# HGRN input and gate projections (gi, gg) rebuilt as a seven-product block multiplication, with DMA-accumulated weight sums and on-chip token sums

A Trainium2 kernel in Tile, reviewed for correctness before it was run.

## The reference

~~~python
import math
import jax, jax.numpy as jnp
from jax import lax
import numpy as np
D_MODEL = 1024
BATCH = 1
SEQ = 512
DEPTH = 1
CHUNK = 64
Q_BLOCK = 128
N_MEM = 256
MIX_WIDTH = D_MODEL
FOX_WIDTH = MIX_WIDTH // 2
HGRN_WIDTH = MIX_WIDTH - FOX_WIDTH
FOX_HEAD_DIM = 64
FOX_HEADS = FOX_WIDTH // FOX_HEAD_DIM
HGRN_KEY_DIM = 128
HGRN_HEADS = HGRN_WIDTH // HGRN_KEY_DIM
HGRN_VAL_DIM = HGRN_WIDTH // HGRN_HEADS
X_HEADS = 4
X_HEAD_DIM = D_MODEL // X_HEADS
D_FF = 4 * D_MODEL
EPS = 1e-6
SPLITS = (FOX_WIDTH, FOX_WIDTH, FOX_WIDTH, FOX_HEADS, HGRN_WIDTH, HGRN_WIDTH, HGRN_WIDTH, HGRN_WIDTH)
IN_COLS = sum(SPLITS)
kernel_name = "hymba_fox_hgrn2_memory_block"
def rmsnorm(x, g):
    xf = x.astype(jnp.float32)
    y = xf * lax.rsqrt(jnp.mean(xf * xf, axis=-1, keepdims=True) + EPS)
    return (y * g.astype(jnp.float32)).astype(x.dtype)
def fox_attention(q, k, v, log_f):
    b_, h_, s_, d_ = q.shape
    nb = s_ // Q_BLOCK
    scale = 1.0 / math.sqrt(d_)
    F = jnp.cumsum(log_f, axis=-1)
    qb = q.reshape(b_, h_, nb, Q_BLOCK, d_).transpose(2, 0, 1, 3, 4)
    Fb = F.reshape(b_, h_, nb, Q_BLOCK).transpose(2, 0, 1, 3)
    pos = jnp.arange(s_, dtype=jnp.int32).reshape(nb, Q_BLOCK)
    key_pos = jnp.arange(s_, dtype=jnp.int32)
    def block(args):
        qi, Fi, pi = args
        s = jnp.einsum('bhqd,bhkd->bhqk', qi, k).astype(jnp.float32) * scale
        s = s + Fi[..., None] - F[:, :, None, :]
        mask = pi[:, None] >= key_pos[None, :]
        s = jnp.where(mask, s, -jnp.inf)
        p = jax.nn.softmax(s, axis=-1)
        return jnp.einsum('bhqk,bhkd->bhqd', p.astype(v.dtype), v)
    out = lax.map(block, (qb, Fb, pos))
    return out.transpose(1, 2, 0, 3, 4).reshape(b_, h_, s_, d_)
def hgrn2_chunkwise(q, f_logit, i, lb):
    b_, s_, _ = q.shape
    n_c = s_ // CHUNK
    def heads(t, d):
        return t.astype(jnp.float32).reshape(b_, n_c, CHUNK, HGRN_HEADS, d).transpose(1, 0, 3, 2, 4)
    lbh = lb.astype(jnp.float32).reshape(HGRN_HEADS, 1, HGRN_KEY_DIM)
    f = lbh + (1.0 - lbh) * jax.nn.sigmoid(heads(f_logit, HGRN_KEY_DIM))
    kk = 1.0 - f
    g = jnp.log(f)
    qq = jax.nn.silu(heads(q, HGRN_KEY_DIM))
    ii = heads(i, HGRN_VAL_DIM)
    causal = jnp.tril(jnp.ones((CHUNK, CHUNK), dtype=bool))
    def step(state, inp):
        qc, kc, ic, gc = inp
        bcum = jnp.cumsum(gc, axis=2)
        diff = bcum[:, :, :, None, :] - bcum[:, :, None, :, :]
        decay = jnp.exp(jnp.where(causal[:, :, None], diff, -jnp.inf))
        attn = jnp.einsum('bhtd,bhsd,bhtsd->bhts', qc, kc, decay)
        intra = jnp.einsum('bhts,bhsv->bhtv', attn, ic)
        inter = jnp.einsum('bhtd,bhdv->bhtv', qc * jnp.exp(bcum), state)
        b_last = bcum[:, :, -1]
        k_dec = kc * jnp.exp(b_last[:, :, None, :] - bcum)
        new_state = jnp.exp(b_last)[..., None] * state + jnp.einsum('bhsd,bhsv->bhdv', k_dec, ic)
        return new_state, intra + inter
    s0 = jnp.zeros((b_, HGRN_HEADS, HGRN_KEY_DIM, HGRN_VAL_DIM), jnp.float32)
    _, outs = lax.scan(step, s0, (qq, kk, ii, g))
    return outs.transpose(1, 0, 3, 2, 4).reshape(b_, s_, HGRN_HEADS, HGRN_VAL_DIM)
def memory_cross_attention(h, mem_n, w_q, w_kv, w_o):
    b_, s_, _ = h.shape
    m_ = mem_n.shape[1]
    q = (h @ w_q).reshape(b_, s_, X_HEADS, X_HEAD_DIM)
    kv = mem_n @ w_kv
    k, v = jnp.split(kv, 2, axis=-1)
    k = k.reshape(b_, m_, X_HEADS, X_HEAD_DIM)
    v = v.reshape(b_, m_, X_HEADS, X_HEAD_DIM)
    s = jnp.einsum('bshd,bmhd->bhsm', q, k).astype(jnp.float32) / math.sqrt(X_HEAD_DIM)
    p = jax.nn.softmax(s, axis=-1)
    o = jnp.einsum('bhsm,bmhd->bshd', p.astype(v.dtype), v).reshape(b_, s_, D_MODEL)
    return o @ w_o
def setup_inputs(seed: int = 0) -> dict:
    key = jax.random.key(seed)
    ks = jax.random.split(key, 20)
    nrm = lambda k, shape, s: jax.random.normal(k, shape, jnp.float32) * s
    gain = lambda k, shape: 1.0 + 0.02 * jax.random.normal(k, shape, jnp.float32)
    return {
        "x": nrm(ks[0], (BATCH, SEQ, D_MODEL), 1.0),
        "mem": nrm(ks[1], (BATCH, N_MEM, D_MODEL), 1.0),
        "norm_mix_g": gain(ks[2], (DEPTH, D_MODEL)),
        "w_in": nrm(ks[3], (DEPTH, D_MODEL, IN_COLS), D_MODEL ** -0.5),
        "fox_f_bias": 1.0 + 0.1 * jax.random.normal(ks[4], (DEPTH, FOX_HEADS), jnp.float32),
        "hgrn_lb_logits": nrm(ks[5], (DEPTH + 1, HGRN_WIDTH), 0.1),
        "hgrn_norm_g": gain(ks[6], (DEPTH, HGRN_VAL_DIM)),
        "w_out": nrm(ks[7], (DEPTH, MIX_WIDTH, D_MODEL), MIX_WIDTH ** -0.5),
        "norm_x_g": gain(ks[8], (DEPTH, D_MODEL)),
        "norm_mem_g": gain(ks[9], (DEPTH, D_MODEL)),
        "w_xq": nrm(ks[10], (DEPTH, D_MODEL, D_MODEL), D_MODEL ** -0.5),
        "w_xkv": nrm(ks[11], (DEPTH, D_MODEL, 2 * D_MODEL), D_MODEL ** -0.5),
        "w_xo": nrm(ks[12], (DEPTH, D_MODEL, D_MODEL), D_MODEL ** -0.5),
        "norm_ff_g": gain(ks[13], (DEPTH, D_MODEL)),
        "w1": nrm(ks[14], (DEPTH, D_MODEL, D_FF), D_MODEL ** -0.5),
        "w2": nrm(ks[15], (DEPTH, D_FF, D_MODEL), D_FF ** -0.5),
        "final_norm_g": gain(ks[16], (D_MODEL,)),
    }
def reference(x, mem, norm_mix_g, w_in, fox_f_bias, hgrn_lb_logits, hgrn_norm_g, w_out,
              norm_x_g, norm_mem_g, w_xq, w_xkv, w_xo, norm_ff_g, w1, w2, final_norm_g):
    b_, s_, _ = x.shape
    lbs = jnp.cumsum(jax.nn.softmax(hgrn_lb_logits.astype(jnp.float32), axis=0), axis=0)
    split_idx = list(np.cumsum(SPLITS)[:-1])
    h = x
    for l in range(DEPTH):
        hn = rmsnorm(h, norm_mix_g[l])
        proj = hn @ w_in[l]
        fq, fk, fv, ff, gq, gf, gi, gg = jnp.split(proj, split_idx, axis=-1)
        to_heads = lambda t: t.reshape(b_, s_, FOX_HEADS, FOX_HEAD_DIM).transpose(0, 2, 1, 3)
        log_f = jax.nn.log_sigmoid((ff + fox_f_bias[l]).astype(jnp.float32)).transpose(0, 2, 1)
        fox_out = fox_attention(to_heads(fq), to_heads(fk), to_heads(fv), log_f)
        fox_out = fox_out.transpose(0, 2, 1, 3).reshape(b_, s_, FOX_WIDTH)
        rec = hgrn2_chunkwise(gq, gf, gi, lbs[l])
        rec = rmsnorm(rec, hgrn_norm_g[l]) * jax.nn.silu(
            gg.astype(jnp.float32).reshape(b_, s_, HGRN_HEADS, HGRN_VAL_DIM))
        rec = rec.reshape(b_, s_, HGRN_WIDTH).astype(h.dtype)
        h = h + jnp.concatenate([fox_out, rec], axis=-1) @ w_out[l]
        mem_n = rmsnorm(mem, norm_mem_g[l])
        h = h + memory_cross_attention(rmsnorm(h, norm_x_g[l]), mem_n, w_xq[l], w_xkv[l], w_xo[l])
        u = rmsnorm(h, norm_ff_g[l]) @ w1[l]
        h = h + jnp.square(jax.nn.relu(u)) @ w2[l]
    return rmsnorm(h, final_norm_g)
_drawn_inputs = setup_inputs
def setup_inputs(seed=0):
    import zlib
    import numpy as np
    out = dict(_drawn_inputs(seed))
    spreads = {}
    factors = {'norm_mix_g': 3.644,
     'fox_f_bias': 2.781,
     'hgrn_lb_logits': 8.0,
     'hgrn_norm_g': 6.769,
     'norm_x_g': 8.0,
     'norm_mem_g': 8.0,
     'norm_ff_g': 11.574,
     'final_norm_g': 8.212}
    for name, (base, spread) in spreads.items():
        noise = np.random.default_rng([zlib.crc32(name.encode()), seed]).standard_normal(out[name].shape)
        drawn = base * np.exp(spread * noise) if base else spread * noise
        out[name] = __import__('jax').numpy.asarray(drawn.astype(out[name].dtype))
    for name, factor in factors.items():
        out[name] = (out[name] * factor).astype(out[name].dtype)
    return out
~~~

## The kernel before

This version passed the check below.

Parts that the change does not touch are left out, as marked.

~~~python
from collections import deque
from contextlib import ExitStack, nullcontext
import concourse.bass as bass
import concourse.tile as tile
from concourse import mybir
from concourse._compat import with_exitstack
from concourse.masks import make_identity
F32 = mybir.dt.float32
R = mybir.dt.float32r
U8 = mybir.dt.uint8
AF = mybir.ActivationFunctionType
ALU = mybir.AluOpType
AX = mybir.AxisListType
P = 128
S = 512
NT = S // P
D = 1024
KC = D // P
M = 256
WT = 256
FH = 8
FD = 64
DFF = 4096
HG = 512
EPS = 1e-6
H1, H2, B0 = 1.0, 1.6, 3.0
GF = 5
WARM, WARM2 = 7, 4
P1, P2, P3, P4, PW = 20, 20, 20, 10, -20
MT, NF = 3, 2
F1, F2, F3, F4, B1 = 1.6, 2.7, 1.5, 1.0, 2.0
FX = (4.4, 4.4, 5.4, 5.4), (3.3, 3.9, 4.5, 5.1)
X1, X2, X3, X4 = 1.5, 2.0, 1.5, 2.0
NEG = -3.0e38
SEVEN = (1, 2, 3, 4, 5, 6, 7)
RAWS, HB, LOADS = 5, 4, 8
COPIES = {7: 2, 16: 1, 17: 0, 21: 1}
PACE = (183.0, 4.7), (306.0, 11.5)
@with_exitstack
def emit(
    ctx: ExitStack,
    tc: tile.TileContext,
    x: bass.AP,
    mem: bass.AP,
    norm_mix_g: bass.AP,
    w_in: bass.AP,
    fox_f_bias: bass.AP,
    hgrn_lb_logits: bass.AP,
    hgrn_norm_g: bass.AP,
    w_out: bass.AP,
# ... lines 51 to 60 left out
):
    nc = tc.nc
    te, ve, ac, gp = nc.tensor, nc.vector, nc.scalar, nc.gpsimd
    x, mem, w_in, w_out = x[0], mem[0], w_in[0], w_out[0]
    w_xq, w_xkv, w_xo, w1, w2 = w_xq[0], w_xkv[0], w_xo[0], w1[0], w2[0]
    out = out[0]
    cp = ctx.enter_context(tc.tile_pool(name="cp", bufs=1))
    wrp = ctx.enter_context(tc.tile_pool(name="wrp", bufs=2))
    whp = ctx.enter_context(tc.tile_pool(name="whp", bufs=4))
    wlp = ctx.enter_context(tc.tile_pool(name="wlp", bufs=4))
    ap_ = ctx.enter_context(tc.tile_pool(name="ap", bufs=4))
    s4p = ctx.enter_context(tc.tile_pool(name="s4p", bufs=12))
    k4p = ctx.enter_context(tc.tile_pool(name="k4p", bufs=4))
    q2p = ctx.enter_context(tc.tile_pool(name="q2p", bufs=4))
    t4p = ctx.enter_context(tc.tile_pool(name="t4p", bufs=1))
    t2p = ctx.enter_context(tc.tile_pool(name="t2p", bufs=10))
    s3p = ctx.enter_context(tc.tile_pool(name="s3p", bufs=3))
    smp = ctx.enter_context(tc.tile_pool(name="smp", bufs=16))
    drp = ctx.enter_context(tc.tile_pool(name="drp", bufs=1, space=bass.MemoryType.DRAM))
    mmp = ctx.enter_context(tc.tile_pool(name="mmp", bufs=3, space=bass.MemoryType.PSUM))
    pvp = ctx.enter_context(tc.tile_pool(name="pvp", bufs=1, space=bass.MemoryType.PSUM))
    scp = ctx.enter_context(tc.tile_pool(name="scp", bufs=2, space=bass.MemoryType.PSUM))
    trp = ctx.enter_context(tc.tile_pool(name="trp", bufs=2, space=bass.MemoryType.PSUM))
    def act_tile(name):
        return ap_.tile([P, KC, S], R, tag="act", name=name)
    def s4(shape, name, dt=F32):
        return s4p.tile([P] + shape, dt, tag="s4", name=name)
    def k4(shape, name, dt=F32):
        return k4p.tile([P] + shape, dt, tag="k4", name=name)
    def q2(name):
        return q2p.tile([P, S], R, tag="q2", name=name)
    def t4(name):
        return t4p.tile([P, D], F32, tag="t4", name=name)
    def t2(name, dt=F32, shape=(S,)):
        return t2p.tile([P] + list(shape), dt, tag="t2", name=name)
    def sm(n, name):
        if n > 8:
            return s3p.tile([P, n], F32, tag="s3", name=name, padded_shape=[P, 32])
        return smp.tile([P, n], F32, tag="sm", name=name, padded_shape=[P, 8])
    def mm(name, shape=(S,)):
        return mmp.tile([P] + list(shape), F32, tag="mm", name=name)
    def pvt(name):
        return pvp.tile([P, S], F32, tag="pv", name=name)
    def sc(name, shape=(S,)):
        return scp.tile([P] + list(shape), F32, tag="sc", name=name)
    def tr(name, shape=(S,)):
        return trp.tile([P] + list(shape), F32, tag="tr", name=name)
    def f(a):
        return a.bitcast(F32)
    def panel(w, n0):
        return [(slice(0, WT), w[:, n0 : n0 + WT].rearrange("(k p) n -> p k n", p=P))]
    def wide(w, *n0s):
        n = S // len(n0s)
        return [
            [(slice(i * n, (i + 1) * n), w[k0 * P : (k0 + 4) * P, n0 : n0 + n].rearrange("(k p) n -> p k n", p=P)) for i, n0 in enumerate(n0s)]
            for k0 in (0, 4)
        ]
    specs = []
    for n0 in (2056, 2312, 1544, 1800, 2568):
        specs.append(panel(w_in, n0))
    specs += wide(w_in, 3080)
    specs += wide(w_in, 2824, 1024)
    specs[4].append((slice(WT, WT + FH), w_in[:, 1536:1544].rearrange("(k p) n -> p k n", p=P)))
    def pair(p):
        return [
            (slice(0, P), w_in[:, p * P : (p + 1) * P].rearrange("(k p) n -> p k n", p=P)),
            (slice(P, 2 * P), w_in[:, 512 + p * P : 512 + (p + 1) * P].rearrange("(k p) n -> p k n", p=P)),
        ]
    specs += [pair(0), pair(1), panel(w_in, 1024 + WT), pair(2), *wide(w_xkv, D), pair(3), *wide(w_xkv, D + S)]
    LATE = len(specs)
    for j in range(4):
        specs.append(panel(w_xkv, j * WT))
    for w in (w_out, w_xq, w_xo):
        for j in range(4):
            specs.append(panel(w, j * WT))
    NG = DFF // HG
    stream = []
    state = {"used": 0, "halves": 0}
    copies, copied = deque(), set()
    UW, UK = WT + FH, KC // 2
    def new_parts(shape, name):
        pad = [P, UK * (UW + FH)]
        hi = whp.tile([P, shape[0] * shape[1]], R, tag="wh", name=f"wh{name}", padded_shape=pad)
        lo = wlp.tile([P, shape[0] * shape[1]], R, tag="wl", name=f"wl{name}", padded_shape=pad)
        return [t.rearrange("p (k n) -> p k n", k=shape[0]) for t in (hi, lo)]
    def split_of(hi, lo, raw):
        def split(what="hl"):
            at = None
            if "h" in what:
                at = ac.activation(hi, raw, AF.Copy)
            if "v" in what:
                ve.tensor_copy(hi, raw)
            if "l" in what:
                at_lo = ve.tensor_tensor(lo, raw, f(hi), ALU.subtract)
                return at or at_lo
            return at
        return split
    def load_unit(name, spec, ks, parts=1, between=None):
        nw = max(sl.stop for sl, _ in spec)
        uk = ks.stop - ks.start
        hi, lo = new_parts([uk, nw], name)
        state["halves"] += 1
        if len(stream) >= LATE and state["halves"] % 3 == 0:
            raw_ = t4(f"wr{name}")
        else:
            raw_ = wrp.tile([P, uk * nw], F32, tag="wr", name=f"wr{name}", padded_shape=[P, UK * UW])
# ... lines 167 to 169 left out
        for q in range(parts):
            qs, src_ks = slice(q * nk, (q + 1) * nk), slice(ks.start + q * nk, ks.start + (q + 1) * nk)
            for sl, src in spec:
                nc.sync.dma_start(raw_[:, qs, sl], src[:, src_ks, :])
# ... lines 174 to 180 left out
    def load_next(parts=2, between=None):
# ... lines 182 to 192 left out
        return splits
    def next_panel():
        while len(stream) < min(state["used"] + 2, len(specs)):
            for split in load_next():
# ... lines 197 to 201 left out
    def chunk(t, k, sl):
# ... lines 203 to 205 left out
        return t[:, k, sl]
    def gemm_fm(ps, wt, col, ahi, alo, n=S, order=range(KC), begun=False):
        whi, wlo = wt
        sl = slice(col, col + P)
        for n_, k in enumerate(order):
# ... lines 211 to 215 left out
            yield presum.tick(3 * n / 2400, at)
    def gemm_tm(ps, wt, ahi, alo, tb, nk=KC):
        whi, wlo = wt
        sl = slice(tb * P, (tb + 1) * P)
        for k in range(nk):
# ... lines 221 to 226 left out
            yield presum.tick(3 * n / 2400, at)
    def gemm_wide(pss, ahi, alo, done):
        for half in range(2):
            whi, wlo = next_panel()
# ... lines 231 to 275 left out
    ident = cp.tile([P, P], F32, name="ident")
    make_identity(nc, ident)
    xt = ap_.tile([P, NT, D], F32, tag="act", name="xt")
    gmr = t2("gmr", F32, (P,))[0:KC, :]
    ac.dma_start(gmr, norm_mix_g[0].rearrange("(k p) -> k p", p=P))
    def load_x(g, n=WT):
        gs = slice(g, g + n)
        nc.sync.dma_start(xt[:, :, gs], x[:, gs].rearrange("(t p) n -> p t n", p=P))
# ... lines 284 to 290 left out
    ve.memset(zero, 0.0)
    act0 = sm(1, "act0")
    ac.activation(act0, zero[:, 0:1], AF.Identity)
    first = load_next(4, more_x)
    rows = t2("rows", F32, (P,))[0:33, :]
    for r, src in ((0, norm_x_g), (8, norm_mem_g), (16, norm_ff_g)):
        nc.sync.dma_start(rows[r : r + 8, :], src[0].rearrange("(k p) -> k p", p=P))
    nc.sync.dma_start(rows[24:25, :], hgrn_norm_g)
    nc.sync.dma_start(rows[25:33, :], hgrn_lb_logits.rearrange("r (k p) -> (r k) p", p=P))
    warm = pvt("warm")
    for _ in range(WARM):
        te.matmul(warm, zero[:, 0:P], zero, start=True, stop=True)
    mhalf = cp.tile([P, 8], F32, name="mhalf")
    ve.memset(mhalf, -0.5)
    ones = cp.tile([P, 1], F32, name="ones")
    ve.memset(ones, 1.0)
    def rstd_of(ms, n, name, r=None):
        e = sm(n, name + "e")
        gp.tensor_scalar(e, ms, 1.0, EPS, op0=ALU.mult, op1=ALU.add)
        if r is None:
            r = sm(n, name)
        gp.tensor_tensor(r, e, mhalf[:, 0:n], op=ALU.pow)
        return r
    def norm_rows(t, name):
        ms = sm(2, name + "m")
        for i in range(2):
            junk = t2(f"{name}j{i}")
# ... lines 318 to 322 left out
    mku = cp.tile([P, 2, 6, 32], U8, name="mku")
    for half in range(2):
        mkf = t2(f"mkf{half}", F32, (6, 64))
        gp.memset(mkf, 1.0)
        for li, m in enumerate(mlev[:-1]):
            v = mkf[:, li, :].rearrange("p (b m) -> p b m", m=m)
            nb = 64 // m
            o = half * m
            gp.affine_select(out=v, in_=v, compare_op=ALU.is_ge, fill=0.0, base=-o, pattern=[[-2 * m, nb], [0, m]], channel_multiplier=1)
            gp.affine_select(out=v, in_=v, compare_op=ALU.is_ge, fill=0.0, base=o + m - 1, pattern=[[2 * m, nb], [0, m]], channel_multiplier=-1)
        gp.tensor_tensor(mkf[:, :, 0:32], mkf[:, :, 0:32], mkf[:, :, 32:64], op=ALU.add)
        gp.tensor_copy(mku[:, half], mkf[:, :, 0:32])
    id64 = cp.tile([P, 64], F32, name="id64")
    gp.tensor_tensor(id64, ident[:, 0:64], ident[:, 64:128], op=ALU.add)
    tri = cp.tile([P, 2, P], F32, name="tri")
    gp.memset(tri, 1.0)
    gp.affine_select(out=tri[:, 0, :], in_=tri[:, 0, :], compare_op=ALU.is_ge, fill=0.0, base=0, pattern=[[1, P]], channel_multiplier=-1)
    hn_hi, hn_lo = act_tile("hn_hi"), act_tile("hn_lo")
    xTd = drp.tile([4, P, 2, S], F32, name="xTd")
    SUMS = {"5": ("00", "01"), "7": ("01", "11"), "6": ("11", "5")}
    def block1(g, rc):
        r, c = int(rc[0]), int(rc[1])
        n0 = g * HG + c * WT
        return w1[r * S : (r + 1) * S, n0 : n0 + WT].rearrange("(k p) n -> p k n", p=P)
    def block2(g, rc):
        r, c = int(rc[0]), int(rc[1])
        k0 = g * HG + r * 2 * P
        return w2[k0 : k0 + 2 * P, c * S : (c + 1) * S].rearrange("(k p) n -> p k n", p=P)
    wsum = {}
    def sum_jobs(kind, g):
        block, shape = (block1, [P, UK, WT]) if kind == "u" else (block2, [P, 2, S])
        for name in SUMS:
            wsum[kind, g, name] = drp.tile(shape, F32, name=f"ws{kind}{g}{name}")
        def first(name):
            dma = nc.sync.dma_start(wsum[kind, g, name], block(g, SUMS[name][0]))
            copied.add((kind, g, name))
            return dma
        def sums():
            for name, (_, b) in SUMS.items():
                while (kind, g, name) not in copied:
                    copies.popleft()()
                src = wsum[kind, g, b] if b in SUMS else block(g, b)
                more = {"max_dma_last_dim": 2048} if b in SUMS else {}
                yield gp.dma_start(wsum[kind, g, name], src, accum_op=ALU.add, **more)
        return [lambda name=name: first(name) for name in SUMS], sums()
    class Presum:
        def __init__(self):
            self.jobs, self.spent, self.next, self.at = deque(), 0.0, PACE[0][0], None
        def emit(self):
            while self.jobs:
                dma = next(self.jobs[0], None)
                if dma is None:
                    self.jobs.popleft()
                    continue
                sync = mybir.DependencyInfo(mybir.DependencyClass.Sync, mybir.DependencyReason.DATA)
                tc.add_manual_dep(dma.ins, self.at.ins.name, sync, reason="presum")
                if self.spent >= PACE[-1][0]:
                    tc.keep_in_program_order(dma)
                if len(self.jobs) > 1:
                    self.jobs[0], self.jobs[1] = self.jobs[1], self.jobs[0]
                return dma
        def tick(self, us, at):
            self.spent, self.at = self.spent + us, at
            while self.jobs and self.spent >= self.next:
                gap = next(gap for begin, gap in reversed(PACE) if self.next >= begin)
                if gap is None:
                    self.next = min(begin for begin, _ in PACE if begin > self.next)
                    continue
                self.emit()
                self.next += gap
            return us
    presum = Presum()
    sets = []
    for g in range(DFF // HG):
        if g + 1 in SEVEN:
            sets.append(sum_jobs("u", g + 1))
        sets.append(sum_jobs("d", g))
    for i in range(0, len(sets), 2):
        for some in zip(*(c for c, _ in sets[i : i + 2])):
            copies.extend(some)
    presum.jobs.extend(j for _, j in sets)
    park = {}
    ms0 = sm(NT, "ms0")
    gv = cp.tile([P, 33], F32, name="gv")
    lmx, lden = sm(4, "lmx"), sm(4, "lden")
    le = cp.tile([P, 2, 4], F32, name="le")
    lb, oml = cp.tile([P, 4], F32, name="lb"), cp.tile([P, 4], F32, name="oml")
    xps = {}
    def x_T(c):
        xps[c] = (tr, sc, pvt)[(0, 0, 1, 1, 2, 0, 0, 1)[c]](f"xn{c}")
        for tb in range(NT):
            te.transpose(xps[c][:, tb * P : (tb + 1) * P], xt[:, tb, c * P : (c + 1) * P], ident)
    def x_hi(c):
        ac.activation(hn_hi[:, c, :], xps[c], AF.Identity, scale=g_mix[:, c : c + 1])
    def x_lo(c):
        ve.scalar_tensor_tensor(hn_lo[:, c, :], xps[c], g_mix[:, c : c + 1], f(hn_hi[:, c, :]), op0=ALU.mult, op1=ALU.subtract)
    def x_park(c):
        part, new_ = c // 2, c // 2 not in park
        if new_:
            park[part] = s4([2, S], f"xT{part}")
        dst = park[part][:, c % 2, :]
        if c % 2 == 0:
            ac.activation(dst, xps[c], AF.Copy)
        else:
            ve.tensor_copy(dst, xps[c])
        if not new_:
            gp.dma_start(xTd[part], park[part])
    def x_sq(tb):
        junk = s4([D], f"x0j{tb}")
        if tb < 2:
            ac.activation(junk, xt[:, tb, :], AF.Square, scale=1.0 / 32.0, accum_out=ms0[:, tb : tb + 1])
        else:
            ve.tensor_tensor_reduce(out=junk, in0=xt[:, tb, :], in1=xt[:, tb, :], scale=1.0 / D, scalar=0.0, op0=ALU.mult, op1=ALU.add, accum_out=ms0[:, tb : tb + 1])
    gmp = pvt("gmp")[:, 0:KC]
    te.transpose(gmp, gmr, ident[0:KC, 0:KC])
    g_mix = cp.tile([P, KC], F32, name="g_mix")
    with tc.manual_schedule(engines={mybir.EngineType.Activation, mybir.EngineType.DVE}):
        ve.tensor_copy(g_mix, gmp)
        x_T(0)
        warm = mm("warm2")
        for _ in range(WARM2):
            te.matmul(warm, zero[:, 0:P], zero, start=True, stop=True)
        first[0]("v")
        x_hi(0)
        x_lo(0)
        first[0]("l")
        wt0 = stream[0]
        state["used"] = 1
        gfps = [mm(f"gf{i}") for i in range(2)]
        def first_rows(w, a, start):
            for i in range(2):
                te.matmul(gfps[i], chunk(w, 0, slice(i * P, (i + 1) * P)), a[:, 0, :], start=start, stop=False)
        first_rows(wt0[0], hn_hi, True)
        x_T(1)
        x_hi(1)
        x_lo(1)
        first_rows(wt0[0], hn_lo, False)
        first_rows(wt0[1], hn_hi, False)
        gfg = [gemm_fm(gfps[i], wt0, i * P, hn_hi, hn_lo, order=range(1, KC), begun=True) for i in range(2)]
        second = []
        def l_soft():
# ... lines 464 to 466 left out
            ve.tensor_tensor(lmx, gv[:, 25:29], gv[:, 29:33], ALU.max)
            ve.tensor_tensor(le, gv[:, 25:33].rearrange("p (r k) -> p r k", r=2), lmx.unsqueeze(1).to_broadcast([P, 2, 4]), ALU.subtract)
            ac.activation(le, le, AF.Exp)
            ve.tensor_tensor(lden, le[:, 0, :], le[:, 1, :], ALU.add)
# ... lines 471 to 473 left out
        jobs = (
            (first[1],),
            (lambda: x_park(0), lambda: x_park(1), first[2]),
            (first[3], lambda: second.extend(load_next())),
            (lambda: x_sq(0), lambda: x_park(3)),
            (lambda: x_park(2), lambda: second[0]("h"), lambda: x_sq(2)),
# ... lines 480 to 498 left out
        gfps.append(mm("gf2"))
        gf2 = gemm_fm(gfps[2], wt1, 0, hn_hi, hn_lo)
        for _ in range(GF):
            next(gf2)
        r0t = cp.tile([P, 2, NT], F32, name="r0")
        r0, r16 = r0t[:, 0, :], r0t[:, 1, :]
        rstd_of(ms0, NT, "r0", r0)
        fb = cp.tile([P, FH], F32, name="fb")
        gp.tensor_copy(fb[:, 0:NT], r0)
        gp.dma_start(fb, fox_f_bias[0].partition_broadcast(P))
        pb = sc("rbc")
        for tb in range(NT):
            te.matmul(pb[:, tb * P : (tb + 1) * P], r0[:, tb : tb + 1].to_broadcast([P, P]), ident, start=True, stop=True)
        rbc = cp.tile([P, S], F32, name="rbc")
        ve.tensor_copy(rbc, pb)
        run_now(gf2)
        gfps.append(mm("gf3"))
        gf3 = gemm_fm(gfps[3], wt1, P, hn_hi, hn_lo)
        Fg, Mv, Sa, Ag = [], [], [], []
        for hp in range(2):
            Fg.append(s4([2, S], f"F{hp}"))
            Mv.append(s4([2, S], f"mov{hp}"))
            Sa.append(s4([2, S], f"sta{hp}"))
        def kt_(h):
            return (Sa, Mv)[h % 2][h // 2][:, h % 2, :]
# ... lines 524 to 529 left out
        def forget(h):
            F_ = Fg[h // 2][:, h % 2, :]
            ac.activation(F_, sg[h], AF.Identity, scale=oml[:, h : h + 1], bias=lb[:, h : h + 1])
            ac.activation(kt_(h), F_, AF.Identity, scale=-1.0, bias=1.0)
        x_park(4)
        x_park(6)
        gate(0)
        gate(1)
        x_park(5)
        third[0]()
        third[1]()
        run_now(gf3)
        gate(2)
        for h in range(3):
            forget(h)
    g_x, g_mem, g_ff, g_h = gv[:, 0:8], gv[:, 8:16], gv[:, 16:24], gv[:, 24:25]
    gate(3)
    forget(3)
    for hp in range(2):
        wt = next_panel()
        for j in range(2):
            h = 2 * hp + j
            ps = mm(f"gq{h}")
            run_now(gemm_fm(ps, wt, j * P, hn_hi, hn_lo))
            ve.tensor_tensor(qt_(h), ps, rbc, ALU.mult)
            ac.activation(qt_(h), qt_(h), AF.Silu)
    def proj_tm(dst, n0, func, name):
        wt = next_panel()
        for tp in range(2):
            ps = mm(f"{name}{n0}{tp}", (2, WT))
            for j in range(2):
                yield from gemm_tm(ps[:, j, :], wt, hn_hi, hn_lo, 2 * tp + j)
            for j in range(2):
                tb = 2 * tp + j
                ac.activation(dst(tb, n0), ps[:, j, :], func, scale=r0[:, tb : tb + 1])
    def proj_wide(dsts, func, name):
        pss = [mm(f"{name}{tb}") for tb in range(NT - 1)] + [pvt(f"{name}3")]
        n = S // len(dsts)
        def done(tb, ps):
            for i, dst in enumerate(dsts):
                ac.activation(dst(tb), ps[:, i * n : (i + 1) * n], func, scale=r0[:, tb : tb + 1])
        yield from gemm_wide(pss, hn_hi, hn_lo, done)
    iv = [s4([2, S], f"iv{t}") for t in range(2)]
    gg = []
    fvt = []
    z = sm(32, "z")
    z3 = z.rearrange("p (t h) -> p t h", h=FH)
    def proj_if():
        wt = next_panel()
        for tb in range(NT):
            ps = mm(f"gi0{tb}", (WT + FH,))
            yield from gemm_tm(ps, wt, hn_hi, hn_lo, tb)
            ac.activation(iv[tb // 2][:, tb % 2, 0:WT], ps[:, 0:WT], AF.Identity, scale=r0[:, tb : tb + 1])
            ve.scalar_tensor_tensor(z3[:, tb, :], ps[:, WT : WT + FH], r0[:, tb : tb + 1], fb, op0=ALU.mult, op1=ALU.add)
    def new(lst, name):
        lst.extend((k4 if name == "gg" else s4)([2, S], f"{name}{t}") for t in range(2))
        return
        yield
    fill.add(proj_if(), "ff")
    fill.add(new(gg, "gg"))
    fill.add(proj_wide([lambda tb: gg[tb // 2][:, tb % 2, :]], AF.Silu, "gg"), "gg")
    def new_fv():
        t = s4([NT, WT], f"fv{len(fvt)}")
        fvt.append(t)
        return lambda tb, n0=0: t[:, tb, :]
    def proj_iv():
        yield from proj_wide([lambda tb: iv[tb // 2][:, tb % 2, WT:S], new_fv()], AF.Identity, "gi")
    fill.add(proj_iv(), "iv")
    Ac = []
    for hp in range(2):
        Ac.append(t2(f"Ac{hp}", F32, (8, 64)))
        dgs = []
        for h in (2 * hp, 2 * hp + 1):
            dgs.append(sc(f"dg{h}", (4, 64)))
            for c in range(NT):
                for o in (0, 64):
                    cs = slice(c * P + o, c * P + o + 64)
                    te.matmul(dgs[-1][o : o + 64, c, :], kt_(h)[:, cs], qt_(h)[:, cs], start=True, stop=True)
        for j in range(2):
            h = 2 * hp + j
            ve.tensor_tensor(Ac[hp][:, 4 * j : 4 * j + 4, :], dgs[j], id64.unsqueeze(1).to_broadcast([P, 4, 64]), ALU.mult)
            gp.tensor_tensor(qt_(h), qt_(h), Fg[hp][:, j, :], op=ALU.mult)
        fill.run(2 * F1)
    Ft = cp.tile([P, NT, FH], F32, name="Ft")
    Fd = drp.tile([FH, S], F32, name="Fd")
    pre, lf = sm(32, "pre"), sm(32, "lf")
    def gates():
        za = sm(32, "za")
        ac.activation(za, z, AF.Abs)
        ac.activation(za, za, AF.Exp, scale=-1.0)
        ac.activation(za, za, AF.Ln, bias=1.0)
        ve.scalar_tensor_tensor(lf, z, 0.0, za, op0=ALU.min, op1=ALU.subtract)
        ve.tensor_copy(pre[:, 0:8], lf[:, 0:8])
        for tb in range(1, NT - 1):
            b8 = slice(tb * FH, (tb + 1) * FH)
            ve.tensor_tensor(pre[:, b8], pre[:, (tb - 1) * FH : tb * FH], lf[:, b8], ALU.add)
    def gate_sums():
        pF = tr("pF", (32,))
        te.matmul(pF, tri[:, 0, :], lf, start=True, stop=False)
        te.matmul(pF[:, FH:32], tri[:, 1, :], pre[:, 0:24], start=False, stop=True)
        ve.tensor_copy(Ft, pF.rearrange("p (t h) -> p t h", h=FH))
    def gate_rows():
# ... lines 632 to 639 left out
    def mixes(m):
        out_ = []
        for hp in range(2):
            mix = t2(f"mix{hp}{m}", F32, (NT, P))
            mv_ = halves(mix.rearrange("p c t -> p (c t)"), m)
            ac.activation(mv_[:, :, 0, :], halves(kt_(2 * hp), m)[:, :, 0, :], AF.Copy)
            ac.activation(mv_[:, :, 1, :], halves(qt_(2 * hp + 1), m)[:, :, 1, :], AF.Copy)
            out_.append(mix)
        return out_
    mixed = mixes(mlev[0])
    for li, m in enumerate(mlev):
# ... lines 651 to 658 left out
        for hp in range(2):
            M_ = Mv[hp]
# ... lines 661 to 668 left out
        for hp, ps in enumerate(lvs):
            F_ = Fg[hp]
# ... lines 671 to 677 left out
            else:
                A_ = s4([8, P], f"A{hp}")
# ... lines 680 to 699 left out
    def keys_behind():
        if 1 in at_k and 1 in at_step:
            order_only = mybir.DependencyInfo(mybir.DependencyClass.NoSync, mybir.DependencyReason.DATA)
            tc.add_manual_dep(at_k[1].ins, at_step[1].ins.name, order_only, reason="first step first")
    def fox_proj(p):
        wt = next_panel()
        fq[p] = [q2(f"q{p}{j}") for j in range(2)]
        ts = t4(f"qk{p}")
        ps = mm(f"pq{p}")
        yield from gemm_fm(ps, wt, 0, hn_hi, hn_lo)
        t = ts[:, 0:S]
        ve.scalar_tensor_tensor(t, ps, 0.125, rbc, op0=ALU.mult, op1=ALU.mult)
        for j in range(2):
            r, r2 = slice(64 * j, 64 * j + 64), slice(64 - 64 * j, 128 - 64 * j)
            ac.activation(fq[p][j][r, :], t[r, :], AF.Copy)
            ve.tensor_tensor(fq[p][j][r2, :], t[r, :], f(fq[p][j][r, :]), ALU.subtract)
        kh, kl = k4([2, S], f"kh{p}", R), k4([2, S], f"kl{p}", R)
        fk[p] = (kh, kl)
        for j in range(2):
            gp.memset(f(kl[64 - 64 * j : 128 - 64 * j, j, :]), 0.0)
        ps = mm(f"pk{p}")
        yield from gemm_fm(ps, wt, P, hn_hi, hn_lo)
        t = ts[:, S:D]
        at_k[p] = ve.tensor_tensor(t, ps, rbc, ALU.mult)
        keys_behind()
        for j in range(2):
            r, r2 = slice(64 * j, 64 * j + 64), slice(64 - 64 * j, 128 - 64 * j)
            ac.activation(kh[r, j, :], t[r, :], AF.Copy)
            ac.activation(kh[r2, j, :], t[r, :], AF.Copy)
            ve.tensor_tensor(kl[r, j, :], t[r, :], f(kh[r, j, :]), ALU.subtract)
    fill.add(fox_proj(0), "proj0")
    fill.until("gg")
    act1 = sm(1, "act1")
    ac.activation(act1, gg[1][:, 1, S - 1 :], AF.Exp, scale=0.0)
    fill.run(F3)
    for hp in range(2):
        pa = tr(f"pa{hp}", (NT, P))
        for c in range(NT):
            te.transpose(pa[:, c, :], Ag[hp][:, 4 + c, :], ident)
        ac.activation(Ag[hp][:, 4:8, :], pa, AF.Copy)
        fill.run(F4)
    fill.add(fox_proj(1), "proj1")
    fF = {}
    def fox_rows(p):
        for h in (2 * p, 2 * p + 1):
            fF[h] = t2(f"nF{h}")
            gp.dma_start(fF[h], Fd[h, :].partition_broadcast(P))
    mt = []
    def load_mem(t):
        m_ = s4([D], f"mt{t}")
        gp.dma_start(m_, mem[t * P : (t + 1) * P, :])
        norm_rows(m_, f"m{t}")
        mt.append(m_)
    load_mem(0)
    mx_hi, mx_lo = act_tile("mx_hi"), act_tile("mx_lo")
    St = None
    pending = None
    def to_mix(c, rec):
        cs = slice(c * P, (c + 1) * P)
        pr = tr(f"pr{c}", (4, P))
        for h in range(4):
            te.transpose(pr[:, h, :], rec[:, h, :], ident)
        ac.activation(mx_hi[:, 4:8, cs], pr, AF.Identity, scale=g_h)
        ve.scalar_tensor_tensor(mx_lo[:, 4:8, cs], pr, g_h, f(mx_hi[:, 4:8, cs]), op0=ALU.mult, op1=ALU.subtract)
    def k_T(c):
        pk = tr(f"pk{c}", (4, P))
        for h in range(4):
# ... lines 767 to 770 left out
        else:
            ac.activation(kts[c], pk, AF.Copy)
    kts = {}
    k_T(0)
    fill.run(F4)
    fill.until("iv")
    for c in range(NT):
        cs = slice(c * P, (c + 1) * P)
        it = iv[c // 2][:, c % 2, :].rearrange("p (h v) -> p h v", v=P)
        gt = gg[c // 2][:, c % 2, :].rearrange("p (h v) -> p h v", v=P)
        po = sc(f"po{c}", (4, P))
        for h in range(4):
            te.matmul(po[:, h, :], Ag[h // 2][:, (h % 2) * 4 + c, :], it[:, h, :], start=True, stop=c == 0)
            if c > 0:
                te.matmul(po[:, h, :], qt_(h)[:, cs], St[:, h, :], start=False, stop=True)
        if c < NT - 1:
            pst = sc(f"pst{c}", (4, P))
            for h in range(4):
                te.matmul(pst[:, h, :], kts[c][:, h, :], it[:, h, :], start=True, stop=True)
            if c < NT - 2:
                k_T(c + 1)
# ... lines 792 to 831 left out
    def mem_v(j):
# ... lines 833 to 835 left out
        js = slice(j * S, (j + 1) * S)
        def done(t, ps):
            ac.activation(xvh[t][:, js], ps, AF.Copy)
            ve.tensor_tensor(xvl[t][:, js], ps, f(xvh[t][:, js]), ALU.subtract)
# ... lines 840 to 1123 left out
    HS = S // 2
    units, raws, copyY, unit_q = {}, {}, {}, deque()
    sqs, comb, hbs = {}, {}, {}
    PRODUCTS = ("1", "5", "6", "2", "7", "3", "4")
    SPLITS = ("1", "6", "5", "2", "7", "3", "4")
    CLOSING = ("1", "5", "6", "2", "3", "7", "4")
    FIRST = ("1", "2", "5", "6", "7", "3", "4")
    QUAD = {"1": "00", "2": "10", "3": "11"}
    raw_n = [0]
    def raw_tile(name):
# ... lines 1134 to 1136 left out
        if raw_n[0] % RAWS in (0, 2):
            return wrp.tile([P, D], F32, tag="wr", name=f"wr{name}", padded_shape=[P, UK * UW])
        return s4([D], f"wr{name}")
    load_q = deque()
    def add_unit(key, shape):
# ... lines 1142 to 1145 left out
        def load():
# ... lines 1147 to 1158 left out
            if (kind, g) == ("u", 1):
                tc.keep_in_program_order(dma)
                order_only = mybir.DependencyInfo(mybir.DependencyClass.NoSync, mybir.DependencyReason.DATA)
                tc.add_manual_dep(dma.ins, first_dma[-1].ins.name, order_only, reason="first group first")
            box.append(raw)
        def prep():
# ... lines 1165 to 1168 left out
            with ahead(0 if late else PW):
                split = split_of(unit[0], unit[1], box[0])()
                if late:
                    order_only = mybir.DependencyInfo(mybir.DependencyClass.NoSync, mybir.DependencyReason.DATA)
                    tc.add_manual_dep(split.ins, copyY[g].ins.name, order_only, reason="copy first")
# ... lines 1174 to 1179 left out
    def add_first(part):
        name = f"u0{part}"
        rc = {"1": "00", "2": "10", "5": "01", "6": "11"}.get(part)
        def load():
# ... lines 1184 to 1188 left out
            if rc[1] == "0":
                raw = wrp.tile([P, D], F32, tag="wr", name=f"wr{name}", padded_shape=[P, UK * UW])
# ... lines 1191 to 1197 left out
    at_w4 = []
    def split_first(part, what="hl"):
        if "h" in what:
            unit_q.popleft()
            units["u", 0, part] = new_parts([UK, WT], f"u0{part}")
        raw = block_sum[part] if part in block_sum else blk[{"1": "00", "2": "10", "3": "11"}[part]]
        return split_of(*units["u", 0, part], raw)(what)
    def first_sum(part, a, b):
        t = a if part == "7" else s4([UK, WT], f"wr0{part}")
        tc.keep_in_program_order(ve.tensor_tensor(t, a, b, ALU.add))
# ... lines 1208 to 1215 left out
    def unit(*key):
# ... lines 1217 to 1230 left out
        return got
    def square(ps, out_, sign=1.0):
        ac.activation(out_, ps, AF.Relu, scale=sign)
        ac.activation(out_, out_, AF.Square)
# ... lines 1235 to 1302 left out
    def x_blocks():
        def part(t, k, h):
            return t[:, k * UK : (k + 1) * UK, h * HS : (h + 1) * HS]
        for n, b in (("1", (0, 0)), ("2", (1, 0)), ("4", (1, 1))):
# ... lines 1307 to 1309 left out
        for i, n in enumerate("5637"):
            xsum[n] = tuple(t[:, i * UK : (i + 1) * UK, :] for t in (xs_hi, xs_lo))
    def x_hi_of(n, ks=slice(0, UK)):
        ac.activation(xsum[n][0][:, ks, :], xd[n][:, ks, :], AF.Copy, scale=-1.0 if n == "6" else 1.0)
    def x_parts(n):
# ... lines 1315 to 1336 left out
    def behind_w4(at, n):
        order_only = mybir.DependencyInfo(mybir.DependencyClass.NoSync, mybir.DependencyReason.DATA)
        tc.add_manual_dep(at.ins, at_w4[n].ins.name, order_only, reason="first group first")
# ... lines 1340 to 1351 left out
    def hidden_ahead(key, n, within=None):
        used = hb_order.index(key)
        for k in hb_order[used : used + n]:
            if k not in hbs and k[0] in comb and (within is None or k[0] in within):
                hidden_part(*k)
    def add_to(ps, rows, half, t, sign):
        a = acc[2 * rows + t][:, half * S : (half + 1) * S]
        if sign > 0:
            return ve.tensor_tensor(a, ps, a, ALU.add)
        return ve.scalar_tensor_tensor(a, ps, -1.0, a, op0=ALU.mult, op1=ALU.add)
    PLAN = {
# ... lines 1363 to 1370 left out
    def mlp_down(gs):
        end = gs[-1] == NG - 1
        banks = {}
        for name in CLOSING if end else PRODUCTS:
# ... lines 1375 to 1379 left out
            for g, t in [(g, t) for t in range(2) for g in gs] if rows_first else [(g, t) for g in gs for t in range(2)]:
# ... lines 1381 to 1401 left out
                for rows, half, sign in goes:
                    at = add_to(ps, rows, half, t, sign)
                    if rows_first and t == 0:
                        order_only = mybir.DependencyInfo(mybir.DependencyClass.NoSync, mybir.DependencyReason.DATA)
                        tc.add_manual_dep(at.ins, at_lo[0].ins.name, order_only, reason="last low half first")
# ... lines 1407 to 1412 left out
    def last_product(gs, banks):
# ... lines 1414 to 1423 left out
        with tc.manual_schedule(engines={mybir.EngineType.Activation, mybir.EngineType.DVE}):
# ... lines 1425 to 1429 left out
            for tb, (half, o, r_) in enumerate(deferred):
# ... lines 1431 to 1433 left out
                tc.add_manual_dep(at.ins, at_u0[0].ins.name, order_only, reason="product 4 first")
# ... lines 1435 to 1468 left out
    def dma_a(queue, tb, o):
        cs = fin[tb][1]
        queue.dma_start(out[rows_(tb), cs], o[:, cs])
    def scale_b(tb, half, o, r, src=None):
        cs = slice(half * S, (half + 1) * S)
        src = acc[tb][:, cs] if src is None else src
        return ve.scalar_tensor_tensor(o[:, cs], src, r, gfin[half], op0=ALU.mult, op1=ALU.mult)
    FINAL = (("2", 0), ("7", 1), ("3", 0))
# ... lines 1477 to 1524 left out
    gfin = [q2p.tile([P, S], F32, tag="q2", name=f"gfin{i}") for i in range(2)]
# ... lines 1526 to 1572 left out
    e2 = cp.tile([P, NT], F32, name="e2")
    eps3 = cp.tile([P, NT], F32, name="eps3")
# ... lines 1575 to 1605 left out
_INS = ['x', 'mem', 'norm_mix_g', 'w_in', 'fox_f_bias', 'hgrn_lb_logits', 'hgrn_norm_g', 'w_out', 'norm_x_g', 'norm_mem_g', 'w_xq', 'w_xkv', 'w_xo', 'norm_ff_g', 'w1', 'w2', 'final_norm_g']
_OUTS = [((1, 512, 1024), 'float32')]
def kernel(**inputs):
# ... lines 1609 to 1615 left out
    for name in _INS:
        a = _np.ascontiguousarray(inputs[name])
        arrays[f"in_{name}_dram"] = a
        args.append(nc.dram_tensor(f"in_{name}_dram", a.shape, _mybir.dt.from_np(a.dtype), kind="ExternalInput").ap())
    for i, (shape, dtype) in enumerate(_OUTS):
        dt = _mybir.dt.from_np(_np.dtype(dtype))
        args.append(nc.dram_tensor(f"out_{i}_dram", shape, dt, kind="ExternalOutput").ap())
# ... lines 1623 to 1628 left out
~~~

## The change

The gi and gg columns of `w_in` (2568 to 3592) are computed as a 2×2 block product with seven half-size multiplications instead of eight, which shortens TensorE work. Weight sums are formed in DRAM by a copy followed by accumulating DMAs. Token differences are formed from the transposed x, which now stays on chip in `park`, and are split into hi/lo parts kept in `mx_hi` and `mx_lo` until the mixer needs those tiles. The first fv panel moves next to the forget-gate columns, and the copy schedule and presum pacing are shifted to match.

~~~diff
--- before.py
+++ after.py
@@ -33,10 +33,10 @@
 X1, X2, X3, X4 = 1.5, 2.0, 1.5, 2.0
 NEG = -3.0e38
 SEVEN = (1, 2, 3, 4, 5, 6, 7)
 RAWS, HB, LOADS = 5, 4, 8
-COPIES = {7: 2, 16: 1, 17: 0, 21: 1}
-PACE = (183.0, 4.7), (306.0, 11.5)
+COPIES = {2: 2, 4: 0, 10: 2, 19: 1, 20: 0, 24: 1}
+PACE = (178.0, 4.7), (301.0, 11.5)
 @with_exitstack
 def emit(
     ctx: ExitStack,
     tc: tile.TileContext,
@@ -115,12 +115,18 @@
             [(slice(i * n, (i + 1) * n), w[k0 * P : (k0 + 4) * P, n0 : n0 + n].rearrange("(k p) n -> p k n", p=P)) for i, n0 in enumerate(n0s)]
             for k0 in (0, 4)
         ]
     specs = []
-    for n0 in (2056, 2312, 1544, 1800, 2568):
+    for n0 in (2056, 2312, 1544, 1800, 1024):
         specs.append(panel(w_in, n0))
-    specs += wide(w_in, 3080)
-    specs += wide(w_in, 2824, 1024)
+    GSUMS = {"5": ("00", "01"), "7": ("01", "11"), "6": ("11", "5"), "4": ("10", "6")}
+    GORDER = ("1", "5", "6", "3", "7", "2", "4")
+    def block0(rc):
+        r, c = int(rc[0]), int(rc[1])
+        return w_in[r * S : (r + 1) * S, 2568 + c * S : 2568 + (c + 1) * S].rearrange("(k p) n -> p k n", p=P)
+    gsum = {name: drp.tile([P, 4, S], F32, name=f"wsg{name}") for name in GSUMS}
+    for name in GORDER:
+        specs.append([(slice(0, S), gsum[name] if name in GSUMS else block0({"1": "00", "2": "10", "3": "11"}[name]))])
     specs[4].append((slice(WT, WT + FH), w_in[:, 1536:1544].rearrange("(k p) n -> p k n", p=P)))
     def pair(p):
         return [
             (slice(0, P), w_in[:, p * P : (p + 1) * P].rearrange("(k p) n -> p k n", p=P)),
@@ -336,8 +342,10 @@
     gp.tensor_tensor(id64, ident[:, 0:64], ident[:, 64:128], op=ALU.add)
     tri = cp.tile([P, 2, P], F32, name="tri")
     gp.memset(tri, 1.0)
     gp.affine_select(out=tri[:, 0, :], in_=tri[:, 0, :], compare_op=ALU.is_ge, fill=0.0, base=0, pattern=[[1, P]], channel_multiplier=-1)
+    park = ap_.tile([P, KC, S], F32, tag="act", name="park")
+    parked = set()
     hn_hi, hn_lo = act_tile("hn_hi"), act_tile("hn_lo")
     xTd = drp.tile([4, P, 2, S], F32, name="xTd")
     SUMS = {"5": ("00", "01"), "7": ("01", "11"), "6": ("11", "5")}
     def block1(g, rc):
@@ -392,17 +400,24 @@
                 self.next += gap
             return us
     presum = Presum()
     sets = []
+    for name, (a, _) in GSUMS.items():
+        for ks in (slice(0, 2), slice(2, 4)):
+            copies.append(lambda name=name, a=a, ks=ks: nc.sync.dma_start(gsum[name][:, ks, :], block0(a)[:, ks, :]))
+    def gate_sums_w():
+        for name, (_, b) in GSUMS.items():
+            for ks in (slice(0, 2), slice(2, 4)):
+                src, more = (gsum[b][:, ks, :], {"max_dma_last_dim": 2048}) if b in GSUMS else (block0(b)[:, ks, :], {})
+                tc.keep_in_program_order(gp.dma_start(gsum[name][:, ks, :], src, accum_op=ALU.add, **more))
     for g in range(DFF // HG):
         if g + 1 in SEVEN:
             sets.append(sum_jobs("u", g + 1))
         sets.append(sum_jobs("d", g))
     for i in range(0, len(sets), 2):
         for some in zip(*(c for c, _ in sets[i : i + 2])):
             copies.extend(some)
     presum.jobs.extend(j for _, j in sets)
-    park = {}
     ms0 = sm(NT, "ms0")
     gv = cp.tile([P, 33], F32, name="gv")
     lmx, lden = sm(4, "lmx"), sm(4, "lden")
     le = cp.tile([P, 2, 4], F32, name="le")
@@ -416,18 +431,16 @@
         ac.activation(hn_hi[:, c, :], xps[c], AF.Identity, scale=g_mix[:, c : c + 1])
     def x_lo(c):
         ve.scalar_tensor_tensor(hn_lo[:, c, :], xps[c], g_mix[:, c : c + 1], f(hn_hi[:, c, :]), op0=ALU.mult, op1=ALU.subtract)
     def x_park(c):
-        part, new_ = c // 2, c // 2 not in park
-        if new_:
-            park[part] = s4([2, S], f"xT{part}")
-        dst = park[part][:, c % 2, :]
+        part, dst = c // 2, park[:, c, :]
         if c % 2 == 0:
             ac.activation(dst, xps[c], AF.Copy)
         else:
             ve.tensor_copy(dst, xps[c])
-        if not new_:
-            gp.dma_start(xTd[part], park[part])
+        parked.add(c)
+        if c ^ 1 in parked:
+            gp.dma_start(xTd[part], park[:, 2 * part : 2 * part + 2, :])
     def x_sq(tb):
         junk = s4([D], f"x0j{tb}")
         if tb < 2:
             ac.activation(junk, xt[:, tb, :], AF.Square, scale=1.0 / 32.0, accum_out=ms0[:, tb : tb + 1])
@@ -544,10 +557,41 @@
             forget(h)
     g_x, g_mem, g_ff, g_h = gv[:, 0:8], gv[:, 8:16], gv[:, 16:24], gv[:, 24:25]
     gate(3)
     forget(3)
+    mx_hi = act_tile("mx_hi")
+    nr0 = sm(NT, "nr0")
+    ve.tensor_scalar(nr0, r0, -1.0, None, op0=ALU.mult)
+    hsum, hdif = {}, {}
+    h1, h2 = slice(0, WT), slice(WT, S)
+    def token_sums():
+        for c in range(KC):
+            ac.activation(park[:, c, :], park[:, c, :], AF.Identity, scale=g_mix[:, c : c + 1])
+        A1a, A2a, A1b, A2b = (park[:, ks, h] for ks in (slice(0, 4), slice(4, 8)) for h in (h1, h2))
+        for name in "5637":
+            hdif[name] = k4([4, WT], f"hd{name}")
+        ve.tensor_tensor(hdif["5"], A2b, A2a, ALU.subtract)
+        ve.tensor_tensor(hdif["6"], hdif["5"], A1a, ALU.add)
+        ve.tensor_tensor(hdif["3"], hdif["6"], A1b, ALU.subtract)
+        ve.tensor_tensor(hdif["7"], A1a, A2a, ALU.subtract)
+    def token_parts():
+        hs = [t.rearrange("p k (h n) -> p (k h) n", h=2) for t in (mx_hi, mx_lo)]
+        for i, name in enumerate("5637"):
+            hi, lo = hsum[name] = [t[:, 4 * i : 4 * i + 4, :] for t in hs]
+            sign = -1.0 if name == "6" else 1.0
+            ac.activation(hi, hdif[name], AF.Copy, scale=sign)
+            ve.scalar_tensor_tensor(lo, hdif[name], sign, f(hi), op0=ALU.mult, op1=ALU.subtract)
+        for name, ks, h in (("1", slice(0, 4), h1), ("2", slice(4, 8), h1), ("4", slice(4, 8), h2)):
+            hsum[name] = hn_hi[:, ks, h], hn_lo[:, ks, h]
     for hp in range(2):
         wt = next_panel()
+        if hp == 0:
+            assert len(copied) == 0 and len(stream) > 3
+            gate_sums_w()
+        if hp == 1:
+            token_sums()
+            mx_lo = act_tile("mx_lo")
+            token_parts()
         for j in range(2):
             h = 2 * hp + j
             ps = mm(f"gq{h}")
             run_now(gemm_fm(ps, wt, j * P, hn_hi, hn_lo))
@@ -573,29 +617,66 @@
     gg = []
     fvt = []
     z = sm(32, "z")
     z3 = z.rearrange("p (t h) -> p t h", h=FH)
-    def proj_if():
+    def proj_ff():
         wt = next_panel()
+        dst = new_fv()
         for tb in range(NT):
             ps = mm(f"gi0{tb}", (WT + FH,))
             yield from gemm_tm(ps, wt, hn_hi, hn_lo, tb)
-            ac.activation(iv[tb // 2][:, tb % 2, 0:WT], ps[:, 0:WT], AF.Identity, scale=r0[:, tb : tb + 1])
+            ac.activation(dst(tb), ps[:, 0:WT], AF.Identity, scale=r0[:, tb : tb + 1])
             ve.scalar_tensor_tensor(z3[:, tb, :], ps[:, WT : WT + FH], r0[:, tb : tb + 1], fb, op0=ALU.mult, op1=ALU.add)
     def new(lst, name):
         lst.extend((k4 if name == "gg" else s4)([2, S], f"{name}{t}") for t in range(2))
         return
         yield
-    fill.add(proj_if(), "ff")
-    fill.add(new(gg, "gg"))
-    fill.add(proj_wide([lambda tb: gg[tb // 2][:, tb % 2, :]], AF.Silu, "gg"), "gg")
     def new_fv():
         t = s4([NT, WT], f"fv{len(fvt)}")
         fvt.append(t)
         return lambda tb, n0=0: t[:, tb, :]
-    def proj_iv():
-        yield from proj_wide([lambda tb: iv[tb // 2][:, tb % 2, WT:S], new_fv()], AF.Identity, "gi")
-    fill.add(proj_iv(), "iv")
+    U, W = [], []
+    def seven(names):
+        def tok(ts, tb):
+            return ts[tb // 2][:, tb % 2, :]
+        def done(name, t, ps):
+            if name == "1":
+                ac.activation(tok(iv, t), ps, AF.Identity, scale=r0[:, t : t + 1])
+            elif name == "2":
+                ve.scalar_tensor_tensor(tok(iv, t), ps, r0[:, t : t + 1], tok(iv, t), op0=ALU.mult, op1=ALU.add)
+            elif name == "4":
+                ac.activation(tok(iv, 2 + t), ps, AF.Identity, scale=r0[:, 2 + t : 3 + t])
+            elif name in "56":
+                ac.activation(tok(gg, t + (2 if name == "5" else 0)), ps, AF.Copy)
+            else:
+                tb = t + (2 if name == "7" else 0)
+                g_ = tok(gg, tb)
+                ve.tensor_tensor(g_, ps, g_, ALU.add)
+                ac.activation(g_, g_, AF.Silu, scale=nr0[:, tb : tb + 1])
+        for name in names:
+            if name == "1":
+                U.extend(mm(f"gU{t}") for t in range(2))
+            elif name == "5":
+                W.extend((mm("gW0"), pvt("gW1")))
+            pss = U if name in "1674" else W
+            whi, wlo = next_panel()
+            xh, xl = hsum[name]
+            for u in range(2):
+                for t, ps in enumerate(pss):
+                    ts_ = slice(t * P, (t + 1) * P)
+                    for kk in range(2):
+                        k = 2 * u + kk
+                        hi, lo, begin, end = xh[:, k, ts_], xl[:, k, ts_], name in "125" and k == 0, k == 3
+                        te.matmul(ps, hi, whi[u][:, kk, :], start=begin, stop=False, skip_group_check=True)
+                        te.matmul(ps, hi, wlo[u][:, kk, :], start=False, stop=False, skip_group_check=True)
+                        at = te.matmul(ps, lo, whi[u][:, kk, :], start=False, stop=end, skip_group_check=True)
+                        yield presum.tick(3 * S / 2400, at)
+                    if u == 1:
+                        done(name, t, ps)
+    fill.add(proj_ff(), "ff")
+    fill.add(new(gg, "gg"))
+    fill.add(seven(GORDER[:5]), "gg")
+    fill.add(seven(GORDER[5:]), "iv")
     Ac = []
     for hp in range(2):
         Ac.append(t2(f"Ac{hp}", F32, (8, 64)))
         dgs = []
@@ -750,9 +831,8 @@
         gp.dma_start(m_, mem[t * P : (t + 1) * P, :])
         norm_rows(m_, f"m{t}")
         mt.append(m_)
     load_mem(0)
-    mx_hi, mx_lo = act_tile("mx_hi"), act_tile("mx_lo")
     St = None
     pending = None
     def to_mix(c, rec):
         cs = slice(c * P, (c + 1) * P)
~~~

## The check

The check is the build for the chip, then a run in the instruction-level simulator with its race detector on. The run must end, and the outputs must be finite and agree with the reference within bounds. The ways it can end:

A. it passes
B. a data race: two accesses to the same memory (SBUF, PSUM or DRAM) that nothing orders, a PSUM bank conflict among them
C. a semaphore race: a wait that different increments can meet, or an increment or clear that is not ordered with a wait and can change what the wait sees
D. deadlock or hang: instructions wait on each other for ever, whether the build finds the cycle, the simulator stops, or the run times out
E. NaN or inf turns up in an output or on the way
F. wrong values: finite, but they differ from the reference by more than the check allows
G. a read of memory that was never written or still holds another tile's data, or an access out of bounds
H. the build refuses the kernel: no space, an operand or instruction that the hardware rules do not allow, or a check of the builder such as low-precision accumulation
I. the chip stops the program with an error

## The review, before the run

**Algebra.** Write tokens as a, b, c, d (A11, A12, A21, A22) and weights as e, f, g, h. The generator in `token_sums` unpacks `A1a, A2a, A1b, A2b` as a, c, b, d.
- M1=ae, M2=bg, M3=(d−c+a−b)h, M4=d(e+f+g+h).
- M5=(d−c)(e+f), M6=−(d−c+a)(e+f+h), M7=(a−c)(f+h).
- M1+M5+M6+M3 = −(af+bh), and M1+M6+M7+M5 = −(cf+dh). Both are minus gg, and Silu takes `scale=nr0`, which is −r0.
- M1+M6+M7+M4 = ce+dg, and M1+M2 = ae+bg. Both are gi.
- The destinations in `done` match, tb offsets included. Column block 0 is 2568 (gi) and block 1 is 3080 (gg).

**PSUM.** U takes two `mm` banks and W takes `mm` plus `pv`, the same set the old `proj_wide` held.
- `begin` is true only for "1", "5" and "2" at k==0. U therefore runs 1→6→7→4, W runs 5→3, and "2" restarts W after the DVE add of "3".
- Intermediate reads fall between matmuls in program order, and Tile orders the reads against the later writes. No `first_mm` clears another group, because each tile is its own bank.
- The next `mm` user in the fill queue is `fox_proj(0)`, queued behind "iv".

**Act slots (4).** xt, hn_hi, hn_lo and park fill them.
- mx_hi and mx_lo are first written in `token_parts`, after the last reads of xt and park.
- Scaling `park` in place must follow the xTd stores. Both touch the same tile, so Tile orders them and xTd keeps raw x.
- `c ^ 1 in parked` parses as `(c ^ 1) in parked`.
- `to_mix` overwrites mx rows only after "iv", when products 5, 6, 3 and 7 are finished.

**k4 and s4 slots.** The four hdif tiles are first written in allocation order 5, 6, 3, 7. They die in `token_parts`, before gg is written.
- For s4, Fg 2 + Mv 2 + Sa 2 + iv 2 + fv0 + A 2 + mt0 = 12 of 12. This is the same set as before with a different write order, and the four old park tiles are gone.

**Weight stream.** `specs[4]` is now the fv panel with the 8 ff columns. `proj_ff` writes `fvt[0]`, so fv order is preserved.
- Wide specs are 4 chunks, read as `whi[u][:, kk, :]` with 2×2 chunks. [2,512] is 1024 elements, within the padded 1056.
- LATE moves with `len(specs)`. Three more specs add six halves, so the `% 3` rotation is unchanged.

**DRAM sums.** The chain is 5 and 7 first, then 6 from 5, then 4 from 6, by halves. Copy, accumulate and load all go through pool tiles, so Tile orders them. The accumulate from another sum has 1024-element rows, under the 2048 limit. Index 6 (product "5") is loaded in program order after `gate_sums_w`.

**Least trusted place.** `gate_sums_w` assumes all eight gsum copies have already left `copies`. `assert len(copied) == 0 and len(stream) > 3` rules out too many pops but not directly too few. The code that reads COPIES is not shown.
- If the default is three per load keyed by stream index, indices 1, 2 and 3 give 3+2+3 = 8 exactly, and the entry `4: 0` then pauses. The first load precedes the filling of the deque.
- The added keys fit that count. Fewer pops would make an accumulate read unwritten DRAM, and more would trip the assert.

**Other checks.**
- Pacing: 56 ticks of 0.64 µs replace 64 column-equivalent ones, about 5 µs less, which matches PACE moving from 183 to 178.
- `act1` reads gg[1][:, 1], the last tile written by "7".
- Each DVE op has at most one PSUM input, and the hi/lo parts are written as float32r by ACT and DVE.
- Numerics: fp32 sums and three-term splits, as the MLP already does. Growth over a few blocks is small.
- Deadlock: Pool accumulates kept in program order wait on earlier sync copies and on earlier accumulates.

A 0.78, B 0.02, C 0.01, D 0.04, E 0.01, F 0.05, G 0.04, H 0.04, I 0.01

Forecast: A

## The result

The version passed the check. It also gave the right result on a Trainium2 chip.

## An earlier try

An earlier version of this change produced NaN or inf:

~~~text
NonfiniteError: wsg6_107 has 131072 nan elements, 100%
~~~

From that version to this one:

~~~diff
--- before.py
+++ after.py
@@ -552,19 +552,18 @@
         third[0]()
         third[1]()
         run_now(gf3)
         gate(2)
         for h in range(3):
             forget(h)
     g_x, g_mem, g_ff, g_h = gv[:, 0:8], gv[:, 8:16], gv[:, 16:24], gv[:, 24:25]
     gate(3)
     forget(3)
-    gate_sums_w()
     mx_hi = act_tile("mx_hi")
     nr0 = sm(NT, "nr0")
     ve.tensor_scalar(nr0, r0, -1.0, None, op0=ALU.mult)
     hsum, hdif = {}, {}
     h1, h2 = slice(0, WT), slice(WT, S)
     def token_sums():
         for c in range(KC):
             ac.activation(park[:, c, :], park[:, c, :], AF.Identity, scale=g_mix[:, c : c + 1])
         A1a, A2a, A1b, A2b = (park[:, ks, h] for ks in (slice(0, 4), slice(4, 8)) for h in (h1, h2))
@@ -579,18 +578,21 @@
         for i, name in enumerate("5637"):
             hi, lo = hsum[name] = [t[:, 4 * i : 4 * i + 4, :] for t in hs]
             sign = -1.0 if name == "6" else 1.0
             ac.activation(hi, hdif[name], AF.Copy, scale=sign)
             ve.scalar_tensor_tensor(lo, hdif[name], sign, f(hi), op0=ALU.mult, op1=ALU.subtract)
         for name, ks, h in (("1", slice(0, 4), h1), ("2", slice(4, 8), h1), ("4", slice(4, 8), h2)):
             hsum[name] = hn_hi[:, ks, h], hn_lo[:, ks, h]
     for hp in range(2):
         wt = next_panel()
+        if hp == 0:
+            assert len(copied) == 0 and len(stream) > 3
+            gate_sums_w()
         if hp == 1:
             token_sums()
             mx_lo = act_tile("mx_lo")
             token_parts()
         for j in range(2):
             h = 2 * hp + j
             ps = mm(f"gq{h}")
             run_now(gemm_fm(ps, wt, j * P, hn_hi, hn_lo))
             ve.tensor_tensor(qt_(h), ps, rbc, ALU.mult)
~~~

## Why

The riskiest place is the DRAM sums, and the earlier try decides it.

**Copy before accumulate.** Each `gsum` tile is written first by a lambda in `copies`, in the order 5, 7, 6, 4 and in two halves each. Then `gp.dma_start(gsum[name][:, ks, :], src, accum_op=ALU.add, **more)` reads and rewrites it. Tile orders the two by the order in which the code emits them. A lambda still in the deque has emitted nothing, so an accumulate emitted ahead of it reads DRAM that was never written.

The earlier try called `gate_sums_w()` one `next_panel()` sooner and failed with "wsg6_107 has 131072 nan elements, 100%". One half of a sum is 128 × 2 × 512 = 131072 elements. Sum 5, from which 6 accumulates, drew no error, so it had been copied, and at least one half of 6 had not. That means at least two and at most five of the eight copies had been emitted.

The review's reading of `COPIES` fits: three for index 1 and two for index 2 give five, so the second half of 6 and all of 4 are missing, and the load of index 3 brings three more. Another reading fits too: an entry holds until the next key and counts for each of a panel's two halves, which gives four at index 2 and four at index 3 before `4: 0` stops the copies. The message does not choose between them. The passing version makes the call after the load of index 3.

The assert's first half bounds the count from above. In the code shown, `copied` gains a name only in an MLP copy, so `len(copied) == 0` means at most the eight gate copies were popped. Its second half, `len(stream) > 3`, asks for four loaded panels, so it guards against too few copies indirectly, through `COPIES`. The passing run, with its right values, shows that all eight had been emitted.

The older `sums()` protects itself with `while (kind, g, name) not in copied: copies.popleft()()`. `gate_sums_w` has no such loop and depends on where it is called.

**Sum chain and loads.** 6 accumulates from 5, and 4 from 6. The dictionary order emits 5 before 6 before 4, and `tc.keep_in_program_order` keeps it. By the lookahead of two panels, the first load from a sum (product "5", index 6) is emitted well after the accumulates. A call placed after that load would have loaded only the first block; not run.

**PSUM.** `begin` holds only for "1", "5" and "2" at k = 0. So U gathers 1, 6, 7, 4, and W gathers 5, 3 and restarts at 2. The copies of partial sums read each bank between products, and Tile orders them against the next matmul. On the chip, continuing after `stop=end` is sound because the Trainium skill's page "PSUM — Partial Sum Buffer" says the last flag has no observable effect on hardware; these matmuls also pass `skip_group_check=True`. Leaving "2" out of `"125"` would add M5+M3 to the gi columns; not run.

**Signs.** M1+M6+M5+M3 and M1+M6+M7+M5 are the negated gate blocks. `scale=nr0` with nr0 = −r0 restores the sign inside Silu. With r0 the gate would be finite and wrong; not run.

**park and slots.** The four "act" slots hold xt, park, hn_hi and hn_lo. `mx_hi` and `mx_lo` are first written in `token_parts`, when xt and park have had their last reads emitted. The xTd stores are emitted in `x_park`, before `token_sums` scales `park` in place, so Tile makes the scaling wait and xTd keeps the unscaled x.

The four `hdif` tiles fill the four "k4" slots in the order they are allocated, 5, 6, 3, 7. Their readers are emitted before gg is first written.

**Not settled.** The code that reads `COPIES` is left out, so the per-load count is inferred. The margin to the error bound is not shown, and no run isolates the PSUM, sign or slot arguments.

## On a chip

The result says this version also gave the right values on a Trainium2 chip, so little is left open for these inputs. The accumulating DMAs still depend on completion waits: the skill's page "DMA: Bandwidth & Descriptors" says nothing holds the destination bytes between an accumulate's read and its write. One right result does not exercise every timing.

## The review in hindsight

The forecast was right. The most useful step was choosing `gate_sums_w` as the least trusted place. Its count, "indices 1, 2 and 3 give 3+2+3 = 8 exactly", was a stated guess at code that is not shown. The earlier try is consistent with it, since by that rule one load fewer gives five copies and leaves half of sum 6 and all of sum 4 unwritten. It does not prove the rule, because four copies would fit the same message.

Saying that the assert does not directly rule out too few pops was also correct, since `len(stream) > 3` counts panels and not copies. The review stated what too few pops would do, "an accumulate read unwritten DRAM", and that is the way the earlier try failed.

One small flaw is in the chances. The simulator fills unwritten memory with NaN, so the mechanism the review trusted least leads naturally to E, yet E got 0.01 while F and G got more. The algebra, the `begin` flags, the act slots and the 56 ticks all stand against the printed code; the 64 rest on `gemm_wide`, whose body is mostly left out.

## What to carry to other kernels

When a buffer's first write sits in a queue of deferred jobs, count how many jobs have been emitted at the line where the reader or accumulator is emitted, because Tile orders accesses by the order in which they are emitted. Check whether an assert bounds that count from both sides; a condition that catches too many pops says nothing of too few, and one on another counter, such as loaded panels, bounds the pops only as far as the schedule linking the two is right. For an accumulating DMA the destination is also an input, so its first copy must be emitted before it. A NaN count can be matched to a slice size to narrow down which piece was missed.
